# A change to a kernel

A Trainium2 kernel in raw Bass. Each change is traced through the code before it is run; then its result is given, and at the end why.

## The inputs

From the reference program:

~~~python
D_MODEL = 1024
BATCH = 1
SEQ = 256
DEPTH = 1
N_META = 16
BLOCK = 128
PREFIX = BLOCK
N_PAD = PREFIX - N_META
ATT_HEADS = 16
ATT_KV_HEADS = 2
ATT_GROUP = ATT_HEADS // ATT_KV_HEADS
ATT_HEAD_DIM = 64
WINDOW = 128
RET_HEADS = 4
RET_KEY_DIM = 128
RET_VALUE_DIM = 256
ATT_Q_W = ATT_HEADS * ATT_HEAD_DIM
ATT_KV_W = ATT_KV_HEADS * ATT_HEAD_DIM
RET_QK_W = RET_HEADS * RET_KEY_DIM
RET_V_W = RET_HEADS * RET_VALUE_DIM
GATE_W = 2 * D_MODEL
SPLIT_POINTS = (ATT_Q_W,
                ATT_Q_W + ATT_KV_W,
                ATT_Q_W + 2 * ATT_KV_W,
                ATT_Q_W + 2 * ATT_KV_W + RET_QK_W,
                ATT_Q_W + 2 * ATT_KV_W + 2 * RET_QK_W,
                ATT_Q_W + 2 * ATT_KV_W + 2 * RET_QK_W + RET_V_W,
                ATT_Q_W + 2 * ATT_KV_W + 2 * RET_QK_W + 2 * RET_V_W)
IN_WIDTH = ATT_Q_W + 2 * ATT_KV_W + 2 * RET_QK_W + 2 * RET_V_W + GATE_W
N_EXPERTS = 32
TOP_K = 4
D_FF = 1024
SWIGLU_ALPHA = 1.702
SWIGLU_LIMIT = 7.0
EPS = 1e-5
def setup_inputs(seed: int = 0) -> dict:
    key = jax.random.key(seed)
    ks = jax.random.split(key, 20)
    f32 = jnp.float32
    nrm = lambda k, s, sc: jax.random.normal(k, s, f32) * sc
    return {
        "x": nrm(ks[0], (BATCH, SEQ, D_MODEL), 1.0),
        "meta_tokens": nrm(ks[1], (N_META, D_MODEL), 1.0),
        "mix_norm_gain": 1.0 + nrm(ks[2], (DEPTH, D_MODEL), 0.02),
        "w_in": nrm(ks[3], (DEPTH, D_MODEL, IN_WIDTH), D_MODEL ** -0.5),
        "q_norm_gain": 1.0 + nrm(ks[4], (DEPTH, ATT_HEAD_DIM), 0.02),
        "k_norm_gain": 1.0 + nrm(ks[5], (DEPTH, ATT_HEAD_DIM), 0.02),
        "attn_sinks": nrm(ks[6], (DEPTH, ATT_HEADS), 0.5),
        "w_attn_branch": nrm(ks[7], (DEPTH, ATT_Q_W, D_MODEL), ATT_Q_W ** -0.5),
        "w_ret_branch": nrm(ks[8], (DEPTH, RET_V_W, D_MODEL), RET_V_W ** -0.5),
        "w_out": nrm(ks[9], (DEPTH, D_MODEL, D_MODEL), D_MODEL ** -0.5),
        "ffn_norm_gain": 1.0 + nrm(ks[10], (DEPTH, D_MODEL), 0.02),
        "w_router": nrm(ks[11], (DEPTH, D_MODEL, N_EXPERTS), D_MODEL ** -0.5),
        "b_router": nrm(ks[12], (DEPTH, N_EXPERTS), 0.01),
        "w_gate_up": nrm(ks[13], (DEPTH, N_EXPERTS, D_MODEL, 2 * D_FF), D_MODEL ** -0.5),
        "b_gate_up": nrm(ks[14], (DEPTH, N_EXPERTS, 2 * D_FF), 0.01),
        "w_down": nrm(ks[15], (DEPTH, N_EXPERTS, D_FF, D_MODEL), D_FF ** -0.5),
        "b_down": nrm(ks[16], (DEPTH, N_EXPERTS, D_MODEL), 0.01),
    }
def setup_inputs(seed=0):
    import zlib
    import numpy as np
    out = dict(_drawn_inputs(seed))
    spreads = {}
    factors = {'q_norm_gain': 6.981,
     'k_norm_gain': 4.021,
     'b_router': 3.115,
     'b_gate_up': 8.0,
     'b_down': 8.0}
    for name, (base, spread) in spreads.items():
        noise = np.random.default_rng([zlib.crc32(name.encode()), seed]).standard_normal(out[name].shape)
        drawn = base * np.exp(spread * noise) if base else spread * noise
        out[name] = __import__('jax').numpy.asarray(drawn.astype(out[name].dtype))
    for name, factor in factors.items():
        out[name] = (out[name] * factor).astype(out[name].dtype)
    return out
~~~

## The kernel

This version passes the check below. Parts that the changes do not touch are left out, as marked.

~~~python
from contextlib import ExitStack
import numpy as np
import concourse.bass as bass
from concourse import mybir
F32 = mybir.dt.float32
I32 = mybir.dt.int32
U32 = mybir.dt.uint32
ALU = mybir.AluOpType
ACT = mybir.ActivationFunctionType
AX = mybir.AxisListType
P = 128
D = 1024
KC = D // P
META, TOK = 16, 256
ALL = META + TOK
BLK = 128
HEADS, DH = 16, 64
PAIRS = HEADS // 2
RH, RDK, RDV = 4, 128, 256
EXPERTS, TOPK, FF = 32, 4, 1024
EPS = 1e-5
# ... lines 22 to 24 left out
CAP = 64
B1K, B2K = META + BLK, META + 2 * BLK
SCW = B1K + B2K
# ... lines 28 to 40 left out
CHUNKS = chunk_table()
AT = {c: i for i, c in enumerate(CHUNKS)}
CONST_COLS = {}
def _const_layout():
    at = 0
# ... lines 46 to 52 left out
PARAM_COLS = {}
def _param_layout():
    at = 0
# ... lines 56 to 61 left out
def constants():
    t = np.zeros((P, N_CONST), np.float64)
    def put(name, a):
        at, n = CONST_COLS[name]
# ... lines 66 to 84 left out
    scale = RDK ** -0.5
# ... lines 86 to 90 left out
def build(nc, xT, mix_w, consts, params, b_down, w_gate_up, w_down, out):
    with ExitStack() as ctx:
        def sem(name):
            return ctx.enter_context(nc.semaphore(name))
# ... lines 95 to 98 left out
        def region(cols):
            at = cursor[0]
# ... lines 101 to 103 left out
        def cut(reg, at, shape, parts=P):
            n = int(np.prod(shape))
            v = reg[0:parts, at:at + n]
            if len(shape) == 2:
                return v.rearrange("p (a b) -> p a b", b=shape[1])
            if len(shape) == 3:
                return v.rearrange("p (a b c) -> p a b c", b=shape[1], c=shape[2])
            return v
        x_sb = cut(region(KC * ALL), 0, (KC, ALL))
        r_u = region(KC * ALL)
        u_sb, u2T = cut(r_u, 0, (KC, ALL)), cut(r_u, 0, (KC, TOK))
        r_q = region(KC * TOK)
        qT, sig_rg, merged = (cut(r_q, 0, (KC, TOK)) for _ in range(3))
        u2tok = cut(r_q, 0, (2, D))
# ... lines 118 to 124 left out
        gate_sb, e_out = cut(r_gate, 0, (4, TOK)), cut(r_gate, 0, (D,))
        r_rq = region(RH * TOK + RH * ALL)
        rqT, rkT = cut(r_rq, 0, (RH, TOK)), cut(r_rq, RH * TOK, (RH, ALL))
        xeT = cut(r_rq, 0, (KC, 2 * CAP))
        rt = 1024
        logits, chosen, wgt, posm = (cut(r_rq, rt + 64 * i, (2, EXPERTS)) for i in range(4))
        top8 = cut(r_rq, rt + 256, (2, 8))
        top8i = cut(r_rq, rt + 272, (2, 8)).bitcast(U32)
        top8f = cut(r_rq, rt + 288, (2, 8))
        neg_top, wsum, wrec = (cut(r_rq, rt + 304 + 2 * i, (2,)) for i in range(3))
# ... lines 135 to 145 stand in the diff
        r_p = region(2 * 2 * SCW + 4 * BLK + 6 * BLK)
        prob = cut(r_p, 0, (2, 2, SCW))
        probT_meta = cut(r_p, 4 * SCW, (4, BLK), META)
        probT = cut(r_p, 4 * SCW + 4 * BLK, (6, BLK))
        sel, selw, selwT = cut(r_p, 0, (2, 2 * CAP)), cut(r_p, 256, (2, 2 * CAP)), cut(r_p, 512, (TOK,))
        rs, rs_meta = cut(r_p, 0, (RH, 3 * BLK)), cut(r_p, RH * 3 * BLK, (RH, TOK), META)
        tmp = cut(region(2 * 2 * TOK), 0, (2, 2 * TOK))
        sq = cut(region(2 * 2 * TOK), 0, (2, 2 * TOK))
        r_mix = region(ALL)
        root = region(ALL)
        par = region(N_PARAM)
        b_dn = cut(region(D), 0, (D,), EXPERTS)
# ... lines 158 to 160 left out
        v_tok = region(2)
        soft = region(40)
        s_max, s_neg, s_sink, s_esink, s_sum, s_den, s_rec = (cut(soft, 4 * i, (2, 2)) for i in range(7))
        def const(name, parts=P):
            at, n = CONST_COLS[name]
            return con[0:parts, at:at + n]
        def param(name):
            at, n = PARAM_COLS[name]
            return par[:, at:at + n]
        ones, ident = const("ones"), const("ident")
        decay = const("decay").rearrange("p (h q) -> p h q", h=RH)
        decay_meta = const("decay_meta", META).rearrange("p (h q) -> p h q", h=RH)
        sinks = param("sinks").rearrange("p (j x) -> p j x", x=2)
        w_rt = param("w_router").rearrange("p (k e) -> p k e", k=KC)
        b_gu = param("b_gate_up").rearrange("p (e c) -> p e c", e=EXPERTS)
# ... lines 176 to 182 stand in the diff
        x_in = [sem("x_in0"), sem("x_in1")]
        early_in, params_in, late_in, bdown_in = sem("early_in"), sem("params_in"), sem("late_in"), sem("bdown_in")
        gained = sem("gained")
        squared = sem("squared")
        mix_stat = sem("mix_stat")
        mix_root = sem("mix_root")
        mix_r = sem("mix_r")
        zeros_set = sem("zeros_set")
        proj_done, proj_read = sem("proj_done"), sem("proj_read")
        k_sq, k_stat, k_root = sem("k_sq"), sem("k_stat"), sem("k_root")
        k_ready, v_turned, v_ready = sem("k_ready"), sem("v_turned"), sem("v_ready")
        q_sq, q_stat, q_root, q_ready = sem("q_sq"), sem("q_stat"), sem("q_root"), sem("q_ready")
        scored, score_read, biased = sem("scored"), sem("score_read"), sem("biased")
        exped, prob_ready = sem("exped"), sem("prob_ready")
        turned, turn_read, att_done, att_read = sem("turned"), sem("turn_read"), sem("att_done"), sem("att_read")
        sig_done = sem("sig_done")
        rv_turned, rv_read = sem("rv_turned"), sem("rv_read")
        rscored, rscore_read = sem("rscored"), sem("rscore_read")
# ... lines 201 to 207 stand in the diff
        wgt_ready, wgt_turned, wgtT_ready = sem("wgt_ready"), sem("wgt_turned"), sem("wgtT_ready")
        sel_ready, selw_ready = sem("sel_ready"), sem("selw_ready")
        units_used = sem("units_used")
        gathered, xe_ready = sem("gathered"), sem("xe_ready")
        raw_copied, gu_turned, gate_read = sem("raw_copied"), sem("gu_turned"), sem("gate_read")
# ... lines 213 to 219 stand in the diff
        def _(sp):
            for h in range(2):
                sp.dma_start(x_sb[:, 4 * h:4 * h + 4], xT[:, 4 * h:4 * h + 4]).then_inc(x_in[h], 16)
            for u in range(NU):
                if u >= SLOTS:
# ... lines 225 to 246 left out
            sp.wait_ge(pairs_ready, 1)
            final = sp.value_load(last_pair_i[0:1, :], min_val=15, max_val=63)
            with sp.Fori(15, final + 1) as n:
                lap = sp.compute_val(n & 15)
                pair_units(n, lap)
            for b in range(4):
                sp.wait_ge(final_ready, b + 1)
                sp.dma_start(out[:, 2 * b:2 * b + 2], x_sb[:, 2 * b:2 * b + 2, META:ALL]).then_inc(stored, 16)
# ... lines 255 to 263 stand in the diff
        @block.tensor
        def _(pe):
            mm, turn = nc.tensor.matmul, nc.tensor.transpose
            def project(c):
                kind, i = CHUNKS[c]
                unit, half = divmod(c, 2)
                if half == 0:
                    pe.wait_ge(landed[unit % SLOTS], 16 * (unit // SLOTS + 1))
                if c >= 2:
                    pe.wait_ge(proj_read, c - 1)
                if kind == "wa" and i == 0:
                    pe.wait_ge(att_read, PAIRS)
                if kind == "wr" and i == 0:
                    pe.wait_ge(ret_ready, RH)
                if kind == "out" and i == 0:
                    pe.wait_ge(proj_read, c)
                w = ring[:, unit % SLOTS].rearrange("p (k n) -> p k n", k=KC)
                for k in range(KC):
                    if kind == "wa":
                        rhs = attT[:, k]
                    elif kind == "wr":
                        rhs = rgT[:, k]
                    elif kind == "out":
                        rhs = merged[:, k]
                    elif kind in ("k", "v", "rk", "rv"):
                        rhs = u_sb[:, k]
                    else:
                        rhs = u_sb[:, k, META:ALL]
                    last = mm(ps[:, PROJ + half, 0:rhs.shape[-1]], w[:, k, half * P:(half + 1) * P], rhs,
                              start=(k == 0), stop=(k == KC - 1))
                last.then_inc(proj_done, 1)
            def mix_stats():
                for k in range(KC):
                    if k % 4 == 0:
# ... lines 298 to 303 stand in the diff
                                  ones[:, 0:1], start=(k == 0), stop=(k == KC - 1))
# ... lines 305 to 310 stand in the diff
                              start=True, stop=True)
                last.then_inc(q_stat, 1)
            def scores(j):
# ... lines 314 to 320 stand in the diff
                    mm(ps[:, SCORE + x, 0:B1K], qT[:, j, 0:BLK], kz[:, x, 0:B1K], start=True, stop=True)
                    last = mm(ps[:, SCORE + x, B1K:SCW], qT[:, j, BLK:TOK], kz[:, x, :], start=True, stop=True)
                last.then_inc(scored, 1)
            def turn_probs(j):
# ... lines 325 to 327 left out
                for x in range(2):
                    p_x = prob[:, j % 2, x]
                    for b, at in ((0, 0), (1, B1K)):
                        turn(ps[0:META, PT_META, (2 * b + x) * BLK:(2 * b + x + 1) * BLK], p_x[:, at:at + META], ident)
                    for c, at in enumerate((META, B1K + META, B1K + META + BLK)):
                        last = turn(ps[:, PT + x, c * BLK:(c + 1) * BLK], p_x[:, at:at + BLK], ident)
# ... lines 334 to 350 stand in the diff
                pe.wait_ge(proj_read, AT[("rv", i)] + 1)
                if i >= 2:
                    pe.wait_ge(rv_read, i - 1)
                t = tmp[:, i % 2]
                turn(ps[0:META, bank, 0:P], t[:, 0:META], ident)
                turn(ps[:, bank, P:2 * P], t[:, META:META + BLK], ident)
                turn(ps[:, bank, 2 * P:3 * P], t[:, META + BLK:ALL], ident).then_inc(rv_turned, 1)
            def ret_scores(h):
# ... lines 359 to 365 left out
                mm(ps[0:META, SCORE + 1, 0:TOK], rkT[:, h, 0:META], q, start=True, stop=True).then_inc(rscored, 1)
            def ret_bank(h):
                return (SCORE, SCORE + 1, PT + 1, PV)[h]
            def retain(h):
# ... lines 370 to 372 left out
                for v in range(2):
# ... lines 374 to 377 left out
                    last = mm(o[:, BLK:TOK], rv_tok[:, 1, f], rs[:, h, TOK:TOK + BLK], start=False, stop=True,
                              skip_group_check=True)
                last.then_inc(ret_done, 1)
            def ret_stats(h):
                pe.wait_ge(ret_sq, h + 1)
                bank = PT_META + h % 2
                if h >= 2:
                    pe.wait_ge(ret_root, h - 1)
                for v in range(2):
                    last = mm(ps[:, bank, 0:TOK], ones, sq[:, h % 2, v * TOK:(v + 1) * TOK], start=(v == 0), stop=(v == 1))
                last.then_inc(ret_stat, 1)
            pe.wait_ge(early_in, 16)
            mix_stats()
# ... lines 391 to 396 stand in the diff
            pe.wait_ge(proj_read, AT[("v", 0)] + 1)
            turn(ps[0:META, PT_META, 0:P], tmp[:, 1, 0:META], ident)
            turn(ps[:, PT, 0:P], tmp[:, 1, META:META + BLK], ident)
            turn(ps[:, PT, P:2 * P], tmp[:, 1, META + BLK:ALL], ident).then_inc(v_turned, 1)
            for j in range(PAIRS):
                project(AT[("q", j)] + 1)
                q_stats(j)
            for i in range(PAIRS + 1):
                c = AT[("rq", 0)] + 2 * i
# ... lines 406 to 427 left out
            project(AT[("wa", 2)])
            ret_stats(0)
            retain(2)
            project(AT[("wa", 3)])
            ret_stats(1)
            retain(3)
            project(AT[("ga", 4)])
# ... lines 435 to 471 stand in the diff
                    for t in range(2):
                        last = mm(o, u2tok[:, t, k * P:(k + 1) * P], sel[:, t], start=(t == 0), stop=(t == 1))
                last.then_inc(gathered, 1)
            def unit_landed(n, q):
# ... lines 476 to 495 left out
            def down(n):
                pe.wait_ge(act_ready, n + 1)
                for q in range(16, 24):
                    j, x = divmod(q, 2)
                    w, half = unit_landed(n, q), slice(x * CAP, (x + 1) * CAP)
                    for f in range(2):
                        k = 2 * (j - 8) + f
                        for b in range(2):
                            last = mm(ps[half, UP + b], e_act[:, k, half],
                                      w[:, f * D + b * 512:f * D + (b + 1) * 512], start=(k == 0), stop=(k == 7))
                    last.then_inc(units_used, 1)
            def add_back(c0, c1):
# ... lines 508 to 515 stand in the diff
                    add_back(0, 4)
                turn_hidden(n)
                if not first:
                    add_back(4, KC)
                if not last_pair:
                    pe.wait_ge(sel_ready, n + 2)
                    pe.wait_ge(gate_read, n + 1)
                    gather()
                down(n)
                pe.wait_ge(selw_ready, n + 1)
                if not last_pair:
                    pe.wait_ge(xe_ready, n + 2)
# ... lines 528 to 544 stand in the diff
            act.dma_start(con[:, 0:N_CONST_EARLY], consts[:, 0:N_CONST_EARLY]).then_inc(early_in, 16)
            act.dma_start(par, params).then_inc(params_in, 16)
            act.dma_start(con[:, N_CONST_EARLY:N_CONST], consts[:, N_CONST_EARLY:N_CONST]).then_inc(late_in, 16)
            act.dma_start(b_dn, b_down).then_inc(bdown_in, 16)
            for h in range(2):
# ... lines 550 to 558 stand in the diff
            def query(j):
                c = AT[("q", j)]
                act.wait_ge(proj_done, c + 1)
                if j >= 2:
                    act.wait_ge(q_stat, j - 1)
                if j == 0:
                    act.wait_ge(k_stat, 1)
# ... lines 566 to 581 stand in the diff
            act.wait_ge(mix_r, 2)
            for b in range(2):
                A(q_norm[:, b], ps[:, PV, b * HEADS:(b + 1) * HEADS].rearrange("p (j x) -> p j x", x=2), ACT.Sqrt,
                  bias=v_tok[:, b:b + 1]).then_inc(q_root, 1)
            for i in range(PAIRS + 1):
                if i > 0:
# ... lines 588 to 592 left out
                    A(probT.rearrange("p (x c) q -> p x (c q)", x=2), ps[:, PT:PT + 2, 0:3 * BLK],
                      ACT.Copy).then_inc(turn_read, 1)
                if i < PAIRS:
# ... lines 596 to 601 left out
                    A(s_esink, s_sink, ACT.Exp).then_inc(exped, 1)
                if i > 0:
                    act.wait_ge(att_done, i)
                    A(attT[:, i - 1], ps[:, PV, 0:TOK], ACT.Copy).then_inc(att_read, 1)
            act.wait_ge(proj_read, AT[("ga", 3)] + 1)
            for h in range(RH):
                A(sig_rg[:, 2 * h:2 * h + 2], rgT[:, 2 * h:2 * h + 2], ACT.Sigmoid).then_inc(sig_done, 1)
            A(gate_sb, gate_sb, ACT.Sigmoid).then_inc(gate_sig, 4)
            def value_read(i):
# ... lines 611 to 614 left out
                A(rv_tok[:, :, f], ps[:, bank, P:3 * P].rearrange("p (c f) -> p c f", c=2), ACT.Copy).then_inc(rv_read, 1)
# ... lines 616 to 619 left out
            def ret_square(h):
# ... lines 621 to 623 left out
                A(sq[:, h % 2], ps[:, ret_bank(h)], ACT.Square).then_inc(ret_sq, 1)
            def ret_sqrt(h):
# ... lines 626 to 628 left out
                A(root[:, 0:TOK], ps[:, PT_META + h % 2, 0:TOK], ACT.Sqrt, bias=const("eps"),
                  scale=1.0 / RDV).then_inc(ret_root, 1)
# ... lines 631 to 638 left out
            for kind in ("ga", "gr"):
                for i in range(4 if kind == "ga" else 0, KC):
                    act.wait_ge(proj_read, AT[(kind, i)] + 1)
                    A(gate_sb[:, i % 4], gate_sb[:, i % 4], ACT.Sigmoid).then_inc(gate_sig, 1)
# ... lines 643 to 653 stand in the diff
            act.wait_ge(wgt_turned, 1)
            A(wgtT, ps[0:EXPERTS, WT, 0:TOK], ACT.Copy).then_inc(wgtT_ready, 1)
            def pair(n):
                act.wait_ge(units_used, 24 * n + 16)
                A(gu_raw[:, 0:8].rearrange("p (b c) f -> p b (c f)", b=2), ps[:, GATE:GATE + 2],
                  ACT.Copy).then_inc(raw_copied, 1)
                act.wait_ge(gate_ready, n + 1)
                A(e_sig, e_gate, ACT.Sigmoid, scale=ALPHA).then_inc(sig_ready, 1)
                act.wait_ge(units_used, 24 * n + 24)
                A(e_out.rearrange("p (b f) -> p b f", b=2), ps[:, UP:UP + 2], ACT.Copy).then_inc(eout_ready, 1)
                act.wait_ge(selw_turned, n + 1)
                A(selwT, ps[:, GATE, 0:TOK], ACT.Copy).then_inc(selwT_ready, 1)
            act.wait_ge(pairs_ready, 1)
            final = act.value_load(last_pair_i[0:1, :], min_val=15, max_val=63)
# ... lines 668 to 670 left out
        def _(dve):
            V = nc.vector
            steps = [0]
            def link(ins):
                steps[0] += 1
                ins.then_inc(vec_step, 1)
                dve.wait_ge(vec_step, steps[0])
            dve.wait_ge(params_in, 16)
            for h in range(2):
                dve.wait_ge(x_in[h], 16)
# ... lines 681 to 690 stand in the diff
                V.tensor_tensor(dst, ps[:, PROJ + c % 2, 0:n], r_mix[:, ALL - n:ALL], ALU.mult).then_inc(proj_read, 1)
            evict(0, tmp[:, 0, 0:ALL])
            evict(1, tmp[:, 1, 0:ALL])
# ... lines 694 to 704 stand in the diff
            link(V.tensor_tensor(q_slope, q_norm, slopes, ALU.mult))
            def place_of(c):
                kind, i = CHUNKS[c]
                return {"rq": rqT, "rk": rkT, "rg": rgT, "ga": gate_sb}[kind][:, i]
            def bias_scores(i):
                dve.wait_ge(scored, i + 1)
                for x in range(2):
                    for b, (lo, hi) in enumerate(((0, B1K), (B1K, SCW))):
                        last = V.scalar_tensor_tensor(prob[:, i % 2, x, lo:hi], const("alibi")[:, lo:hi],
# ... lines 714 to 736 left out
            dve.wait_ge(proj_read, evict_first)
# ... lines 738 to 747 left out
            for h in range(RH):
                for v in range(2):
# ... lines 750 to 755 left out
                    if v == 0:
# ... lines 757 to 759 left out
                        V.tensor_tensor(rs_meta[:, h], ps[0:META, SCORE + 1, 0:TOK], decay_meta[:, h],
                                        ALU.mult).then_inc(rscore_read, 1)
                dve.wait_ge(sig_done, h + 1)
                link(V.tensor_tensor(rgT[:, 2 * h:2 * h + 2], rgT[:, 2 * h:2 * h + 2], sig_rg[:, 2 * h:2 * h + 2], ALU.mult))
            def ret_out(h):
# ... lines 765 to 770 left out
                V.tensor_tensor(g, g, ps[:, bank].rearrange("p (v t) -> p v t", v=2), ALU.mult).then_inc(ret_ready, 1)
            def merge(c):
# ... lines 773 to 777 left out
                elif kind == "wa":
                    dve.wait_ge(gate_sig, i + 1)
                    dve.wait_ge(proj_done, c + 1)
                    V.tensor_tensor(merged[:, i], b, gate_sb[:, i % 4], ALU.mult).then_inc(proj_read, 1)
                elif kind == "wr":
                    dve.wait_ge(gate_sig, KC + i + 1)
                    dve.wait_ge(proj_done, c + 1)
                    gated = tmp[:, (i + 1) % 2, 0:TOK]
                    link(V.tensor_tensor(gated, b, gate_sb[:, i % 4], ALU.mult))
                    V.tensor_tensor(merged[:, i], merged[:, i], gated, ALU.add).then_inc(proj_read, 1)
                elif kind == "out":
# ... lines 789 to 794 stand in the diff
                    ret_out(0)
                if c == AT[("ga", 4)]:
                    ret_out(1)
                if c == AT[("ga", 5)]:
                    ret_out(2)
# ... lines 800 to 847 stand in the diff
                V.tensor_tensor(sel.rearrange("p t (x s) -> p t x s", x=2),
                                col.rearrange("p (a b s) -> p a b s", a=1, b=1).to_broadcast([P, 2, 2, CAP]),
                                place.rearrange("p t (x o) -> p t x o", o=1).to_broadcast([P, 2, 2, CAP]),
                                ALU.is_equal).then_inc(sel_ready, 1)
            def weigh(n, lap):
                w = wgt[:, :, bass.ds(2 * lap, 2)]
                dve.wait_ge(sel_ready, n + 1)
                V.tensor_tensor(selw.rearrange("p t (x s) -> p t x s", x=2), sel.rearrange("p t (x s) -> p t x s", x=2),
                                w.rearrange("p t (x o) -> p t x o", o=1).to_broadcast([P, 2, 2, CAP]),
                                ALU.mult).then_inc(selw_ready, 1)
            def columns_read(n):
                dve.wait_ge(gathered, n + 1)
                V.tensor_copy(xeT.rearrange("p (b c) s -> p b (c s)", b=2), ps[:, GATE:GATE + 2]).then_inc(xe_ready, 1)
            def hidden(n, lap):
                def link(ins, k):
                    ins.then_inc(vec_step, 1)
                    dve.wait_ge(vec_step, 2 * n + step0 + k)
                def biased(out, bank, half, sem_read, sem_value):
                    for b in range(2):
                        at = 8 * half + 4 * b
                        bias = b_gu[:, bass.ds(2 * lap, 2), at:at + 4].rearrange("p x (k s) -> p k x s", s=1)
# ... lines 869 to 877 left out
                biased(e_gate, GATE, 0, gate_read, n + 1)
                V.tensor_scalar(e_gate, e_gate, LIMIT, None, ALU.min).then_inc(gate_ready, 1)
                biased(e_up, UP, 1, up_biased, n + 1)
                link(V.tensor_scalar(e_up, e_up, LIMIT, -LIMIT, ALU.min, ALU.max), 1)
# ... lines 882 to 888 stand in the diff
                weigh(n, lap)
                if not last_pair:
                    dve.wait_ge(selw_ready, n + 1)
                    select(next_lap, next_rnd)
# ... lines 893 to 908 stand in the diff
    q, kv, rq, rv = HEADS * DH, 2 * DH, RH * RDK, RH * RDV
    base = {"q": 0, "k": q, "v": q + kv, "rq": q + 2 * kv}
    base["rk"] = base["rq"] + rq
    base["rv"] = base["rk"] + rq
    base["rg"] = base["rv"] + rv
    base["ga"] = base["rg"] + rv
    base["gr"] = base["ga"] + D
    a = np.arange(DH)
# ... lines 917 to 958 left out
~~~

## The check

Each version is built for the chip and then run in the instruction-level simulator with its race detector on. The run must end, and the outputs must be finite and agree with the reference within bounds. A version can fail by a data race, a semaphore race, a deadlock, NaN or inf, wrong values, a read of memory that it has not written, or a refusal by the build. The simulator fills memory that was never written with NaN and refuses most reads of bytes that still belong to an earlier tile. The race detector takes semaphore waits and drains, with what follows from them, as order. Queue order serves between TensorE's matmuls and transposes, except in the row-tile case below; on another engine it does not order a compute instruction's write after an earlier compute instruction's read, whatever the distance. It also counts as data races, when nothing orders them, two engines on one PSUM bank and 32-partition quadrant, reads included; two matmuls from different row tiles of one tiling mode into one bank and quadrant; and two Pool instructions in which different Q7 cores both read or both write the same 16 partitions, the cores being counted from each operand's start partition. A wait on an engine's compute instruction covers its earlier compute instructions. Most reads of SBUF or PSUM bytes last written under another tensor's name are refused, padding included.

## Change 1, to the kernel above

~~~diff
--- before.py
+++ after.py
@@ -135,11 +135,12 @@
         n_max, n_over, n_tmp = (cut(r_rq, rt + 310 + i, (1,)) for i in range(3))
         last_pair_i = cut(r_rq, rt + 314, (1,)).bitcast(I32)
         count = cut(r_rq, rt + 316, (EXPERTS,))
+        root_tok, r_tok = (cut(r_rq, rt + 348 + 2 * i, (2,)) for i in range(2))
         wgtT = cut(r_rq, rt + 352, (TOK,), EXPERTS)
         r_rv = region(3 * D)
         kz = cut(r_rv, 0, (2, ALL))
-        vz = cut(r_rv, 2 * ALL, (2, 2, P))
-        vz_meta = cut(r_rv, 2 * ALL + 4 * P, (2, P), META)
+        v_kv = cut(r_rv, 2 * ALL, (2, P))
+        v_meta = cut(r_rv, 2 * ALL + 2 * P, (P,), META)
         rv_tok, rv_meta = cut(r_rv, 0, (2, D)), cut(r_rv, 2 * D, (D,), META)
         hsq = cut(r_rv, 0, (KC, TOK))
         gu_raw = cut(r_rv, 0, (16, P))
@@ -176,7 +177,7 @@
         slopes = const("slopes").rearrange("p (b j x) -> p b j x", b=2, x=2)
         ps = ctx.enter_context(nc.psum_tensor("ps", [P, 8, 512], F32))
         PROJ, SCORE, PT_META, PT, PV = 0, 2, 4, 5, 7
-        COUNT, WT, LOGIT = 0, 1, 3
+        COUNT, WT, LOGIT = 2, 3, 3
         GATE, UP, Y = 0, 2, 4
         y_ps = ps[:, Y:Y + 4, :].rearrange("p b (c t) -> p (b c) t", t=TOK)
         landed = [sem(f"landed{i}") for i in range(SLOTS)]
@@ -201,7 +202,7 @@
         ret_done, ret_sq, ret_stat, ret_root, ret_ready = (sem("ret_done"), sem("ret_sq"), sem("ret_stat"),
                                                           sem("ret_root"), sem("ret_ready"))
         gate_sig = sem("gate_sig")
-        h_sq, h_stat, h_root, u2_ready = sem("h_sq"), sem("h_stat"), sem("h_root"), sem("u2_ready")
+        h_sq, h_root, h_r, u2_ready = sem("h_sq"), sem("h_root"), sem("h_r"), sem("u2_ready")
         u2_turned, u2tok_ready = sem("u2_turned"), sem("u2tok_ready")
         logit_done, top_ready, route_exp = sem("logit_done"), sem("top_ready"), sem("route_exp")
         chosen_ready, counted, pairs_ready = sem("chosen_ready"), sem("counted"), sem("pairs_ready")
@@ -213,7 +214,7 @@
         up_biased, gate_ready = sem("up_biased"), sem("gate_ready")
         sig_ready, act_ready, eout_ready = sem("sig_ready"), sem("act_ready"), sem("eout_ready")
         selw_turned, selwT_ready = sem("selw_turned"), sem("selwT_ready")
-        scattered, final_ready, stored = sem("scattered"), sem("final_ready"), sem("stored")
+        summed, final_ready, stored = sem("summed"), sem("final_ready"), sem("stored")
         vec_step = sem("vec_step")
         block = ctx.enter_context(nc.Block())
         @block.sync
@@ -255,9 +256,7 @@
             sp.wait_ge(stored, 64)
         @block.gpsimd
         def _(pool):
-            empty = (kz[DH:P, 0, :], kz[0:DH, 1, :], vz[:, 0, :, DH:P], vz[:, 1, :, 0:DH],
-                     vz_meta[:, 0, DH:P], vz_meta[:, 1, 0:DH])
-            for n, v in enumerate(empty):
+            for n, v in enumerate((kz[DH:P, 0, :], kz[0:DH, 1, :])):
                 if n >= 1:
                     pool.wait_ge(zeros_set, n)
                 nc.gpsimd.memset(v, 0.0).then_inc(zeros_set, 1)
@@ -298,6 +297,7 @@
                         pe.wait_ge(squared, k // 4 + 1)
                     last = mm(ps[:, SCORE, 0:ALL], ones, xsq[:, k], start=(k == 0), stop=(k == KC - 1))
                 last.then_inc(mix_stat, 1)
+            def mix_stats_by_token():
                 for b in range(2):
                     for k in range(KC):
                         last = mm(ps[:, PV, 32 + b:33 + b], xsq[:, k, META + b * BLK:META + (b + 1) * BLK],
@@ -305,6 +305,8 @@
                 last.then_inc(mix_stat, 1)
             def q_stats(j):
                 pe.wait_ge(q_sq, j + 1)
+                if j == 0:
+                    pe.wait_ge(mix_root, 2)
                 for b in range(2):
                     at = b * HEADS + 2 * j
                     last = mm(ps[:, PV, at:at + 2], sq[:, j % 2, b * BLK:(b + 1) * BLK], const("halves"),
@@ -314,7 +316,7 @@
                 if j == 0:
                     pe.wait_ge(q_ready, 1)
                     pe.wait_ge(k_ready, 2)
-                    pe.wait_ge(zeros_set, 6)
+                    pe.wait_ge(zeros_set, 2)
                 else:
                     pe.wait_ge(score_read, j)
                 for x in range(2):
@@ -334,17 +336,20 @@
                 last.then_inc(turned, 1)
             def attend(j):
                 if j == 0:
-                    pe.wait_ge(v_ready, 4)
+                    pe.wait_ge(v_ready, 1)
                     pe.wait_ge(q_root, 2)
                 else:
                     pe.wait_ge(att_read, j)
                 pe.wait_ge(turn_read, j + 1)
                 for b in range(2):
-                    o = ps[:, PV, b * BLK:(b + 1) * BLK]
-                    for x in range(2):
-                        mm(o, vz_meta[:, x], probT_meta[:, 2 * b + x], start=(x == 0), stop=False)
-                        for c in range(b + 1):
-                            last = mm(o, vz[:, x, c], probT[:, 3 * x + b + c], start=False, stop=(x == 1 and c == b))
+                    for c in range(-1, b + 1):
+                        for x in range(2):
+                            f = slice(x * DH, (x + 1) * DH)
+                            o = ps[f, PV, b * BLK:(b + 1) * BLK]
+                            if c < 0:
+                                mm(o, v_meta[:, f], probT_meta[:, 2 * b + x], start=True, stop=False)
+                            else:
+                                last = mm(o, v_kv[:, c, f], probT[:, 3 * x + b + c], start=False, stop=(c == b))
                 last.then_inc(att_done, 1)
             def turn_value(i):
                 bank = PT_META + i % 2
@@ -391,6 +396,7 @@
             pe.wait_ge(gained, 2)
             project(0)
             project(1)
+            mix_stats_by_token()
             project(2)
             pe.wait_ge(k_sq, 1)
             mm(ps[:, PT + 1, 0:ALL], const("heads2"), sq[:, 0, 0:ALL], start=True, stop=True).then_inc(k_stat, 1)
@@ -435,37 +441,33 @@
             ret_stats(2)
             project(AT[("ga", 5)])
             ret_stats(3)
-            for c in range(AT[("ga", 5)] + 1, len(CHUNKS)):
+            for c in range(AT[("ga", 5)] + 1, AT[("out", 0)]):
                 project(c)
-            for k in range(KC):
+            def route(k):
+                pe.wait_ge(u2_ready, k + 1)
                 pe.wait_ge(h_sq, k + 1)
-                last = mm(ps[:, SCORE, 0:TOK], ones, hsq[:, k], start=(k == 0), stop=(k == KC - 1))
-            last.then_inc(h_stat, 1)
-            pe.wait_ge(u2_ready, KC)
-            for t in range(2):
-                for k in range(KC):
-                    last = mm(ps[:, LOGIT, t * EXPERTS:(t + 1) * EXPERTS], u2T[:, k, t * P:(t + 1) * P], w_rt[:, k],
-                              start=(k == 0), stop=(k == KC - 1))
-            last.then_inc(logit_done, 1)
-            for t in range(2):
-                for k in range(KC):
+                for t in range(2):
+                    block_t = slice(t * P, (t + 1) * P)
+                    mm(ps[:, LOGIT, t * EXPERTS:(t + 1) * EXPERTS], u2T[:, k, block_t], w_rt[:, k],
+                       start=(k == 0 and t == 0), stop=(k == KC - 1), skip_group_check=True)
+                    at = 2 * EXPERTS + t
+                    last = mm(ps[:, LOGIT, at:at + 1], hsq[:, k, block_t], ones[:, 0:1],
+                              start=False, stop=(k == KC - 1), skip_group_check=True)
+                last.then_inc(logit_done, 1)
+                for t in range(2):
                     last = turn(ps[:, Y + 2 * t + k // 4, (k % 4) * P:(k % 4 + 1) * P], u2T[:, k, t * P:(t + 1) * P], ident)
                 last.then_inc(u2_turned, 1)
+            for k in range(KC):
+                project(AT[("out", k)])
+                if k >= 1:
+                    route(k - 1)
+            route(KC - 1)
             pe.wait_ge(chosen_ready, 1)
             mm(ps[:, COUNT, 0:EXPERTS], const("tri"), chosen[:, 0], start=True, stop=True)
             mm(ps[:, COUNT, EXPERTS:2 * EXPERTS], ones, chosen[:, 0], start=True, stop=False)
             mm(ps[:, COUNT, EXPERTS:2 * EXPERTS], const("tri"), chosen[:, 1], start=False, stop=True)
             mm(ps[:, COUNT, 2 * EXPERTS:3 * EXPERTS], ones, chosen[:, 0], start=True, stop=False)
             mm(ps[:, COUNT, 2 * EXPERTS:3 * EXPERTS], ones, chosen[:, 1], start=False, stop=True).then_inc(counted, 1)
-            pe.wait_ge(wgt_ready, 1)
-            for t in range(2):
-                last = turn(ps[0:EXPERTS, WT, t * P:(t + 1) * P], wgt[:, t], ident)
-            last.then_inc(wgt_turned, 1)
-            pe.wait_ge(wgtT_ready, 1)
-            pe.wait_ge(bdown_in, 16)
-            pe.wait_ge(u2tok_ready, 2)
-            for c in range(KC):
-                mm(y_ps[:, c], b_dn[:, c * P:(c + 1) * P], wgtT, start=(c % 2 == 0), stop=False, skip_group_check=True)
             def gather():
                 for k in range(KC):
                     o = ps[:, GATE + k // 4, (k % 4) * P:(k % 4 + 1) * P]
@@ -508,8 +510,7 @@
                 for c in range(c0, c1):
                     last = mm(y_ps[:, c], e_out[:, c * P:(c + 1) * P], selwT, start=False, stop=False,
                               skip_group_check=True)
-                if c1 == KC:
-                    last.then_inc(scattered, 1)
+                return last
             def pair(n, first, last_pair):
                 gate_up(n)
                 if not first:
@@ -528,17 +529,27 @@
                 for t in range(2):
                     last = turn(ps[:, GATE, t * P:(t + 1) * P], selw[:, t], ident)
                 last.then_inc(selw_turned, 1)
+            pe.wait_ge(u2tok_ready, 2)
+            pe.wait_ge(sel_ready, 1)
+            gather()
+            pe.wait_ge(wgt_ready, 1)
+            for t in range(2):
+                last = turn(ps[0:EXPERTS, WT, t * P:(t + 1) * P], wgt[:, t], ident)
+            last.then_inc(wgt_turned, 1)
+            pe.wait_ge(wgtT_ready, 1)
+            pe.wait_ge(bdown_in, 16)
+            for c in range(KC):
+                mm(y_ps[:, c], b_dn[:, c * P:(c + 1) * P], wgtT, start=(c % 2 == 0), stop=False, skip_group_check=True)
+            pair(0, True, False)
             pe.wait_ge(pairs_ready, 1)
             final = pe.value_load(last_pair_i[0:1, :], min_val=15, max_val=63)
-            pe.wait_ge(sel_ready, 1)
-            gather()
-            pair(0, True, False)
             with pe.Fori(1, final) as n:
                 pair(n, False, False)
             pair(final, False, True)
             pe.wait_ge(eout_ready, final + 1)
             pe.wait_ge(selwT_ready, final + 1)
-            add_back(0, KC)
+            for b in range(4):
+                add_back(2 * b, 2 * b + 2).then_inc(summed, 1)
         @block.scalar
         def _(act):
             A = nc.scalar.activation
@@ -550,9 +561,8 @@
                 act.wait_ge(x_in[h], 16)
                 A(xsq[:, 4 * h:4 * h + 4], x_sb[:, 4 * h:4 * h + 4], ACT.Square).then_inc(squared, 1)
             act.wait_ge(early_in, 16)
-            act.wait_ge(mix_stat, 2)
+            act.wait_ge(mix_stat, 1)
             A(root, ps[:, SCORE, 0:ALL], ACT.Sqrt, bias=const("eps"), scale=1.0 / D).then_inc(mix_root, 1)
-            A(v_tok, ps[:, PV, 32:34], ACT.Copy, scale=1.0 / D).then_inc(mix_root, 1)
             act.wait_ge(params_in, 16)
             act.wait_ge(proj_read, 1)
             A(sq[:, 0, 0:ALL], tmp[:, 0, 0:ALL], ACT.Square).then_inc(k_sq, 1)
@@ -566,16 +576,14 @@
                 A(sq[:, j % 2, 0:TOK], ps[:, PROJ + c % 2, 0:TOK], ACT.Square).then_inc(q_sq, 1)
                 act.wait_ge(proj_read, c)
                 A(qT[:, j], ps[:, PROJ + c % 2, 0:TOK], ACT.Copy, scale=param("q_gain")).then_inc(proj_read, 1)
+            act.wait_ge(mix_stat, 2)
+            A(v_tok, ps[:, PV, 32:34], ACT.Copy, scale=1.0 / D).then_inc(mix_root, 1)
             query(0)
             act.wait_ge(mix_r, 1)
             A(root, ps[:, PT + 1, 0:ALL], ACT.Sqrt, bias=const("eps"), scale=1.0 / DH).then_inc(k_root, 1)
             act.wait_ge(v_turned, 1)
-            act.wait_ge(zeros_set, 6)
-            for x in range(2):
-                f = slice(x * DH, (x + 1) * DH)
-                A(vz_meta[:, x, f], ps[0:META, PT_META, f], ACT.Copy).then_inc(v_ready, 1)
-                A(vz[:, x, :, f], ps[:, PT, 0:2 * P].rearrange("p (c f) -> p c f", c=2)[:, :, f],
-                  ACT.Copy).then_inc(v_ready, 1)
+            A(v_meta, ps[0:META, PT_META, 0:P], ACT.Copy)
+            A(v_kv, ps[:, PT, 0:2 * P].rearrange("p (c f) -> p c f", c=2), ACT.Copy).then_inc(v_ready, 1)
             for j in range(1, PAIRS):
                 query(j)
             act.wait_ge(q_stat, PAIRS)
@@ -643,11 +651,14 @@
             for k in range(KC):
                 act.wait_ge(proj_read, AT[("out", k)] + 1)
                 A(hsq[:, k], x_sb[:, k, META:ALL], ACT.Square).then_inc(h_sq, 1)
-            act.wait_ge(h_stat, 1)
-            A(root[:, 0:TOK], ps[:, SCORE, 0:TOK], ACT.Sqrt, bias=const("eps"), scale=1.0 / D).then_inc(h_root, 1)
+            act.wait_ge(logit_done, KC)
+            A(root_tok, ps[:, LOGIT, 2 * EXPERTS:2 * EXPERTS + 2], ACT.Sqrt, bias=const("eps"),
+              scale=1.0 / D).then_inc(h_root, 1)
+            act.wait_ge(u2_turned, KC)
+            act.wait_ge(h_r, 1)
             for t in range(2):
-                act.wait_ge(u2_turned, t + 1)
-                A(u2tok[:, t].rearrange("p (b f) -> p b f", b=2), ps[:, Y + 2 * t:Y + 2 * t + 2], ACT.Copy).then_inc(u2tok_ready, 1)
+                A(u2tok[:, t].rearrange("p (b f) -> p b f", b=2), ps[:, Y + 2 * t:Y + 2 * t + 2], ACT.Copy,
+                  scale=r_tok[:, t:t + 1]).then_inc(u2tok_ready, 1)
             act.wait_ge(top_ready, 1)
             for t in range(2):
                 A(wgt[:, t], logits[:, t], ACT.Exp, bias=neg_top[:, t:t + 1]).then_inc(route_exp, 1)
@@ -681,10 +692,9 @@
                 for k in range(4 * h, 4 * h + 4):
                     last = V.tensor_scalar(u_sb[:, k], x_sb[:, k], param("mix_gain")[:, k:k + 1], None, ALU.mult)
                 last.then_inc(gained, 1)
-            dve.wait_ge(mix_root, 2)
+            dve.wait_ge(mix_root, 1)
             V.reciprocal(r_mix, root).then_inc(mix_r, 1)
-            V.tensor_scalar(v_tok, v_tok, EPS, DH * EPS, ALU.add, ALU.mult).then_inc(mix_r, 1)
-            dve.wait_ge(mix_r, 2)
+            dve.wait_ge(mix_r, 1)
             def evict(c, dst):
                 n = dst.shape[-1]
                 dve.wait_ge(proj_done, c + 1)
@@ -694,11 +704,13 @@
             dve.wait_ge(k_root, 1)
             dve.wait_ge(proj_read, 2)
             link(V.reciprocal(root, root))
-            dve.wait_ge(zeros_set, 6)
+            dve.wait_ge(zeros_set, 2)
             for x in range(2):
                 f = slice(x * DH, (x + 1) * DH)
                 V.scalar_tensor_tensor(kz[f, x], tmp[f, 0, 0:ALL], param("k_gain")[f], root[f], ALU.mult,
                                        ALU.mult).then_inc(k_ready, 1)
+            dve.wait_ge(mix_root, 2)
+            V.tensor_scalar(v_tok, v_tok, EPS, DH * EPS, ALU.add, ALU.mult).then_inc(mix_r, 1)
             dve.wait_ge(q_root, 2)
             V.reciprocal(q_rho, q_norm).then_inc(q_ready, 1)
             dve.wait_ge(late_in, 16)
@@ -789,6 +801,8 @@
                     dve.wait_ge(proj_done, c + 1)
                     h = x_sb[:, i, META:ALL]
                     V.tensor_tensor(h, h, b, ALU.add).then_inc(proj_read, 1)
+                    dve.wait_ge(proj_read, c + 1)
+                    V.tensor_scalar(u2T[:, i], h, param("ffn_gain")[:, i:i + 1], None, ALU.mult).then_inc(u2_ready, 1)
             for c in range(AT[("wa", 0)], len(CHUNKS)):
                 merge(c)
                 if c == AT[("wa", 3)]:
@@ -800,48 +814,36 @@
                 if c == AT[("ga", 5)] + 1:
                     ret_out(3)
             dve.wait_ge(h_root, 1)
-            dve.wait_ge(proj_read, len(CHUNKS))
-            r2 = tmp[:, 0, 0:TOK]
-            link(V.reciprocal(r2, root[:, 0:TOK]))
-            for k in range(KC):
-                V.scalar_tensor_tensor(u2T[:, k], x_sb[:, k, META:ALL], param("ffn_gain")[:, k:k + 1], r2, ALU.mult,
-                                       ALU.mult).then_inc(u2_ready, 1)
-            dve.wait_ge(logit_done, 1)
-            br = param("b_router").rearrange("p (o e) -> p o e", o=1).to_broadcast([P, 2, EXPERTS])
-            link(V.tensor_tensor(logits, ps[:, LOGIT, 0:2 * EXPERTS].rearrange("p (t e) -> p t e", t=2), br, ALU.add))
+            V.reciprocal(r_tok, root_tok).then_inc(h_r, 1)
+            dve.wait_ge(h_r, 1)
             for t in range(2):
-                link(V.max(top8[:, t], logits[:, t]))
+                last = V.scalar_tensor_tensor(logits[:, t], ps[:, LOGIT, t * EXPERTS:(t + 1) * EXPERTS], r_tok[:, t:t + 1],
+                                              param("b_router"), ALU.mult, ALU.add)
+            link(last)
+            for t in range(2):
+                last = V.max(top8[:, t], logits[:, t])
+            link(last)
             V.tensor_scalar(neg_top, top8[:, :, 0], -1.0, None, ALU.mult).then_inc(top_ready, 1)
             for t in range(2):
-                link(V.max_index(top8i[:, t], top8[:, t], logits[:, t]))
+                last = V.max_index(top8i[:, t], top8[:, t], logits[:, t])
+            link(last)
             link(V.tensor_copy(top8f, top8i))
-            i32 = const("iota")[:, 0:EXPERTS]
-            for t in range(2):
-                link(V.tensor_scalar(chosen[:, t], i32, top8f[:, t, 0:1], None, ALU.is_equal))
-                for r in range(1, TOPK):
-                    ins = V.scalar_tensor_tensor(chosen[:, t], i32, top8f[:, t, r:r + 1], chosen[:, t], ALU.is_equal, ALU.add)
-                    if t == 1 and r == TOPK - 1:
-                        ins.then_inc(chosen_ready, 1)
-                        dve.wait_ge(chosen_ready, 1)
-                    else:
-                        link(ins)
+            hit = tmp[:, 0, 0:2 * TOPK * EXPERTS].rearrange("p (t r e) -> p t r e", t=2, r=TOPK)
+            i32 = const("iota")[:, 0:EXPERTS].rearrange("p (a b e) -> p a b e", a=1, b=1)
+            link(V.tensor_tensor(hit, i32.to_broadcast([P, 2, TOPK, EXPERTS]),
+                                 top8f[:, :, 0:TOPK].rearrange("p t (r o) -> p t r o", o=1).to_broadcast(
+                                     [P, 2, TOPK, EXPERTS]), ALU.is_equal))
+            link(V.tensor_tensor(hit[:, :, 0:2], hit[:, :, 0:2], hit[:, :, 2:4], ALU.add))
+            V.tensor_tensor(chosen, hit[:, :, 0], hit[:, :, 1], ALU.add).then_inc(chosen_ready, 1)
+            dve.wait_ge(chosen_ready, 1)
             dve.wait_ge(route_exp, 2)
             link(V.tensor_tensor(wgt, wgt, chosen, ALU.mult))
             link(V.tensor_reduce(wsum, wgt, AX.X, ALU.add))
-            link(V.reciprocal(wrec, wsum))
-            V.tensor_scalar(wgt[:, 0], wgt[:, 0], wrec[:, 0:1], None, ALU.mult)
-            V.tensor_scalar(wgt[:, 1], wgt[:, 1], wrec[:, 1:2], None, ALU.mult).then_inc(wgt_ready, 1)
             dve.wait_ge(counted, 1)
             pos = ps[:, COUNT, 0:2 * EXPERTS].rearrange("p (t e) -> p t e", t=2)
             link(V.scalar_tensor_tensor(posm, pos, 1.0, chosen, ALU.add, ALU.mult))
+            V.tensor_copy(count, ps[:, COUNT, 2 * EXPERTS:3 * EXPERTS])
             link(V.tensor_scalar(posm, posm, -1.0, None, ALU.add))
-            link(V.tensor_copy(count, ps[:, COUNT, 2 * EXPERTS:3 * EXPERTS]))
-            link(V.tensor_reduce(n_max, count, AX.X, ALU.max))
-            link(V.tensor_scalar(n_over, n_max, float(CAP), 16.0, ALU.is_gt, ALU.mult))
-            for r in (2, 3):
-                link(V.tensor_scalar(n_tmp, n_max, float(r * CAP), 16.0, ALU.is_gt, ALU.mult))
-                link(V.tensor_tensor(n_over, n_over, n_tmp, ALU.add))
-            V.tensor_scalar(last_pair_i, n_over, 15.0, None, ALU.add).then_inc(pairs_ready, 1)
             def select(lap, rnd):
                 place = posm[:, :, bass.ds(2 * lap, 2)]
                 col = const("iota")[:, bass.ds(CAP * rnd, CAP)]
@@ -882,7 +884,6 @@
                 link(V.scalar_tensor_tensor(e_up, e_up, 1.0, e_gate, ALU.add, ALU.mult), 2)
                 dve.wait_ge(sig_ready, n + 1)
                 V.tensor_tensor(e_act, e_up, e_sig, ALU.mult).then_inc(act_ready, 1)
-            step0 = steps[0]
             def pair(n, lap, next_lap, next_rnd, first, last_pair):
                 if not first:
                     dve.wait_ge(selw_turned, n)
@@ -893,16 +894,27 @@
                 hidden(n, lap)
                 if not last_pair:
                     columns_read(n + 1)
+            select(0, 0)
+            link(V.reciprocal(wrec, wsum))
+            V.tensor_scalar(wgt[:, 0], wgt[:, 0], wrec[:, 0:1], None, ALU.mult)
+            V.tensor_scalar(wgt[:, 1], wgt[:, 1], wrec[:, 1:2], None, ALU.mult).then_inc(wgt_ready, 1)
+            link(V.tensor_reduce(n_max, count, AX.X, ALU.max))
+            link(V.tensor_scalar(n_over, n_max, float(CAP), 16.0, ALU.is_gt, ALU.mult))
+            for r in (2, 3):
+                link(V.tensor_scalar(n_tmp, n_max, float(r * CAP), 16.0, ALU.is_gt, ALU.mult))
+                link(V.tensor_tensor(n_over, n_over, n_tmp, ALU.add))
+            V.tensor_scalar(last_pair_i, n_over, 15.0, None, ALU.add).then_inc(pairs_ready, 1)
+            step0 = steps[0]
+            columns_read(0)
             dve.wait_ge(pairs_ready, 1)
             final = dve.value_load(last_pair_i[0:1, :], min_val=15, max_val=63)
-            select(0, 0)
-            columns_read(0)
+            dve.wait_ge(wgt_ready, 1)
             pair(0, 0, 1, 0, True, False)
             with dve.Fori(1, final) as n:
                 pair(n, n & 15, (n + 1) & 15, ((n + 1) >> 4) & 3, False, False)
             pair(final, 15, 0, 0, False, True)
-            dve.wait_ge(scattered, final + 1)
             for b in range(4):
+                dve.wait_ge(summed, b + 1)
                 h = x_sb[:, 2 * b:2 * b + 2, META:ALL]
                 V.tensor_tensor(h, h, y_ps[:, 2 * b:2 * b + 2], ALU.add).then_inc(final_ready, 1)
 def _chunk_columns():
~~~

### Trace

1. The diff, in order.
 - Layout: `root_tok`, `r_tok` are added in `r_rq`; `vz`, `vz_meta` become `v_kv`, `v_meta`.
 - PSUM: `COUNT` moves to bank 2, `WT` to bank 3. `LOGIT` stays at bank 3.
 - Semaphores: `h_stat` becomes `h_r`, `scattered` becomes `summed`.
 - Pool: memsets go from six to two.
 - PE: the per-token mix statistic runs after `project(1)`; `q_stats` waits on `mix_root`; `attend` writes partition halves; `route(k)` is interleaved with the out chunks; gather precedes the weight turn; `add_back` returns its last matmul; the final add is in four parts.
 - ACT: `v_tok` is later, V copies are two, `root_tok` is per token, and `u2tok` is scaled by `r_tok`.
 - DVE: `v_tok` is later, `u2T` is unnormalised, top-k uses `hit`, and the normalisation and pair count follow `select(0, 0)`.

2. Layout. With rt = 1024, `count` is rt+316..348, `root_tok` rt+348..350, `r_tok` rt+350..352, and `wgtT` starts at rt+352. Nothing overlaps. `v_kv` is 544..800 of `r_rv` and `v_meta` 800..928, beyond `kz` at 0..544.

3. Mix statistic. PE raises `mix_stat` to 1, runs `project(0)`, `project(1)`, then fills PV columns 32 and 33 and raises it to 2. ACT takes `root` at 1, later waits for 2 and copies `v_tok`, giving `mix_root` 2. Could `q_stats(0)` write bank PV during that read? `pe.wait_ge(mix_root, 2)` stands before its first matmul. Is there a cycle? ACT needs only `mix_stat` 2 and its earlier `k_sq`, both ahead of anything PE waits for from `query(0)`. No cycle.

4. Could `xsq` be overwritten before the later read? Its declaration is left out. It needs 8 * 272 = 2176 columns, so `tmp`, `sq` (1024 each) and `r_q` (2048) cannot hold it, and the layout lines of `r_rv` and `r_p` do not name it. The visible writes in the new window include `u_sb`, `tmp`, `sq[:, 0]`, `root`, `r_mix` and `kz`. No visible writer hits it.

5. `mix_r`. DVE's reciprocal makes it 1, the `v_tok` update makes it 2 after `mix_root` 2. ACT waits for 1 before rewriting `root`, and for 2 before using `v_tok` as bias. DVE reaches `q_root` 2 only after issuing the `v_tok` update, so neither blocks.

6. Zeros and V. Pool reaches 2, and the waits at DVE and `scores(0)` are both 2. ACT writes `v_meta` without an increment, then `v_kv` with `v_ready` 1. PE waits for 1, which covers the earlier copy. The old zero halves of `vz` are no longer read. Turned probabilities reuse banks 4 and 5. The waits at the head of `turn_probs` are left out.

7. `attend`. For b=0, c runs -1, 0; for b=1, c runs -1, 0, 1. The index `3*x+b+c` gives 0, then 1 and 2, plus 3 for x=1, as before. Does the x=1 start clear x=0's open sum? The Trainium skill, on PSUM, says a start clears the bank only in the quadrants written. x=0 writes partitions 0..63 and x=1 writes 64..127, so the sums are separate. The b=1 start clears bits of finished b=0 columns only, data intact. The row tile starts at partition 0 in each matmul, so no two row tiles share the bank. Output at partition 64 with M=64 matches the column-tile position. `att_done` is on the last matmul, and matmuls complete in order. This closes.

8. `route` banks. Banks 3 and 4..7 served retention. The first `wr` chunk waits `ret_ready` RH, and each ret_out follows the square and root reads of its head. All those reads precede `route(0)`.

9. `route` trips. PE does out 0, out 1, route 0; out 2, route 1; finally out 7, route 6, route 7. Route k needs `u2_ready` k+1 and `h_sq` k+1, both fed by out k, already issued. `project(out k)` needs `proj_read` c-1, met by DVE two chunks earlier, and out 0 also needs `proj_read` c, met by DVE one chunk earlier. No deadlock. DVE waits `proj_read` c+1 before reading `h` for `u2T`, so its own write has finished.

10. `u2T` overlays `u_sb`. Could DVE overwrite columns still read? DVE writes after `proj_done` of an out chunk, and PE issues every `u_sb` reader before the out loop. `u2tok` overlays `merged`, and ACT writes it only after `u2_turned` 8, behind out 7.

11. LOGIT accumulation. At k=0, t=0, start clears all of bank 3's bits. Columns 64, 32..63 and 65 then find clear bits and overwrite; from k=1 everything adds. No other start hits bank 3 until the weight turn. Each column therefore holds its full sum. ACT reads columns 64:66 after `logit_done` 8. DVE reads after `h_root`, so ACT is off the bank.

12. Algebra. The row scale factors out of a token: `(x*gain) @ w * r + b` equals the old logit. `u2tok` has tokens on partitions, so `scale=r_tok[:, t:t + 1]` is the right axis. ACT waits `h_r`.

13. Top-k. The linked second operation covers the first of each pair. `hit` takes 2*4*32 = 256 columns of `tmp[:, 0]`; the last `gated` reader there completed through `proj_read`. Broadcasts have three free dimensions, the same form as `select`. Slots 0+2 and 1+3 are added, then together, giving all four choices. Each step is linked or waited.

14. COUNT in bank 2. DVE's count copy and position reads are covered by `link` on the last `posm` step, before `select` raises `sel_ready`. PE waits `sel_ready` 1 before gather and thus before any UP write. Bank 3: DVE and ACT reads of LOGIT precede `wgt_ready`, and ACT's WT read precedes `wgtT_ready`, both awaited before `pair(0, ...)`. Banks 0 and 1 were read by DVE before `sel_ready`.

15. Could the reordering deadlock? DVE raises `sel_ready`, `wgt_ready` and `pairs_ready`, then waits `gathered` 1. PE gathers before waiting on weights. ACT turns `wgtT`, then waits `pairs_ready`, already raised. `weigh` reads `wgt` after `dve.wait_ge(wgt_ready, 1)`. `step0` is taken after the last plain link, so `hidden` values match. PE's pair 0 precedes its own `pairs_ready` wait and needs no `final`.

16. Bias seed. Y banks are rewritten only after `u2tok_ready` 2. Even c starts each bank and odd c finds clear bits.

17. End. `y_ps[:, 2b:2b+2]` is exactly bank 4+b. DVE reads it at `summed` b+1 while PE writes later banks. Each bank has its own increment. The `e_out` rewrite waits `units_used` 24n+24, behind the previous add_back, so it never needed `scattered`.

18. No fault was found. The riskiest access is the split, interleaved accumulation in bank PV, closed by `o = ps[f, PV, b * BLK:(b + 1) * BLK]` with quadrant-wise clearing. Next is the shared LOGIT bank, closed by `start=(k == 0 and t == 0)`. What remains uncertain is the unseen placement of `xsq` and the unseen waits. The forecast is a pass.

Verdict before the run: it passes the check (chance of passing: 87 in 100).

### Result

The version passed the check.

## Why change 1 passed

A near version failed with a data race:

~~~text
PsumBankConflict: PSUM bank conflict (core 0): PE WRITE(ps) and the earlier Activation READ(ps) both use PSUM bank 7, partitions 0-31, and nothing orders them: the earlier instruction is Activation instruction #14 and engine PE is only synchronized with Activation instructions through #9.
Prior Instruction I-2365 : ACT Activation wait:S[mix_stat]>=2 out=[dt.float32@arena_set+27590:[[28320, 128], [1, 2]]] in=[dt.float32@ps_set+3616:[[4096, 128], [1, 2]], 0, 0.0009765625, 0] func=ActivationFunctionType.Copy  update:S[mix_root]++1
[cut]
~~~

From that version to this one:

~~~diff
--- before.py
+++ after.py
@@ -306,4 +306,6 @@
             def q_stats(j):
                 pe.wait_ge(q_sq, j + 1)
+                if j == 0:
+                    pe.wait_ge(mix_root, 2)
                 for b in range(2):
                     at = b * HEADS + 2 * j
@@ -575,4 +577,6 @@
                 act.wait_ge(proj_read, c)
                 A(qT[:, j], ps[:, PROJ + c % 2, 0:TOK], ACT.Copy, scale=param("q_gain")).then_inc(proj_read, 1)
+            act.wait_ge(mix_stat, 2)
+            A(v_tok, ps[:, PV, 32:34], ACT.Copy, scale=1.0 / D).then_inc(mix_root, 1)
             query(0)
             act.wait_ge(mix_r, 1)
@@ -581,6 +585,4 @@
             A(v_meta, ps[0:META, PT_META, 0:P], ACT.Copy)
             A(v_kv, ps[:, PT, 0:2 * P].rearrange("p (c f) -> p c f", c=2), ACT.Copy).then_inc(v_ready, 1)
-            act.wait_ge(mix_stat, 2)
-            A(v_tok, ps[:, PV, 32:34], ACT.Copy, scale=1.0 / D).then_inc(mix_root, 1)
             for j in range(1, PAIRS):
                 query(j)
~~~

The easiest place to break is bank 7 (`PV`) at the first query statistic. ACT reads its columns 32 and 33 in `A(v_tok, ps[:, PV, 32:34], ACT.Copy, scale=1.0 / D)`, and `q_stats(0)` writes the same bank and quadrants from PE. The check counts any two engines on one bank and quadrant as a race, columns aside, and the Trainium skill's PSUM page makes the same pair a real collision.

This version keeps them apart twice. `pe.wait_ge(mix_root, 2)` stands before the first matmul of `q_stats(0)`. The copy also stands before `query(0)`, so the wait on `q_sq` at 1 covers it, since a wait on an engine's compute instruction covers its earlier compute instructions.

The near version had neither. Its copy came after `query(0)` and the V copies, and `q_stats(0)` waited only for `q_sq`. The message names that read: `S[mix_stat]>=2`, `ps_set+3616` (7 * 512 + 32), scale 1/1024, ACT instruction #14, with PE synchronized only through #9. In the kernel before the change the copy stood ahead of `query(0)`, so `q_sq` protected it.

On a chip. No chip run of this version is shown, and a pass in the simulator leaves that open.

The trace in hindsight. The forecast was right. Step 3 decided it: it asked whether `q_stats(0)` could write bank PV during the `v_tok` read and closed that with `pe.wait_ge(mix_root, 2)`. It did not note that the copy's place before `query(0)` orders the read as well. Step 15 says "ACT turns `wgtT`"; PE turns it into bank 3 and ACT copies it to `wgtT`. Step 18 ranks the split sums in PV first, while the near version broke at the read of step 3. Step 4 rests on the unprinted place of `xsq`, and step 6 on left-out waits in `turn_probs`; the pass settles both for the simulator. The rest recounts correctly.

To carry over. When a change moves one engine's read of a PSUM bank later in its queue, check that the semaphore the next writer of that bank waits on is raised by that read or by a later compute instruction or drain of the same engine, or follows from a wait on one of these or from such a drain, even where the columns differ.
